# A change to a kernel

A Trainium2 kernel in raw Bass. Each change is traced through the code before it is run; then its result is given, and at the end why.

## The inputs

From the reference program:

~~~python
D_MODEL = 1024
BATCH = 1
SEQ = 128
DEPTH = 2
DEC_BATCH = 1
DEC_SEQ = 512
PAST_LEN = 128
GRID_W = 64
HEAD_DIM = 64
MIX_WIDTH = D_MODEL
GROUP_WIDTH = MIX_WIDTH // 4
N_HEADS_A = GROUP_WIDTH // HEAD_DIM
KV_HEADS_A = 2
Q_PER_KV = N_HEADS_A // KV_HEADS_A
N_HEADS_C = GROUP_WIDTH // HEAD_DIM
N_FOURIER_GROUPS = GROUP_WIDTH // HEAD_DIM
FOURIER_GROUP_DIM = HEAD_DIM
SHORT_CONV = 3
DELTA_CHUNK = 64
Q_BLOCK = 128
ROPE_THETA = 10000.0
D_FF = 2816
N_MOD = 9
EPS = 1e-6
SPLIT_SIZES = (N_HEADS_A * HEAD_DIM, KV_HEADS_A * HEAD_DIM, KV_HEADS_A * HEAD_DIM,
               GROUP_WIDTH, GROUP_WIDTH, GROUP_WIDTH,
               GROUP_WIDTH, GROUP_WIDTH, GROUP_WIDTH, GROUP_WIDTH,
               N_HEADS_C, N_HEADS_C, N_HEADS_C, N_HEADS_C,
               GROUP_WIDTH)
PROJ_WIDTH = sum(SPLIT_SIZES)
kernel_name = 'hybrid_diffusion_parallel_groups_step'
~~~

The reference program's inputs, by name, type and shape:

~~~text
x_prompt: float32 [1, 128, 1024]
x_sample: float32 [1, 512, 1024]
c: float32 [1, 1024]
cache_k: float32 [1, 2, 2, 128, 64]
cache_v: float32 [1, 2, 2, 128, 64]
state_delta: float32 [1, 2, 2, 4, 64, 64]
c_ctx: float32 [1024]
mod_w: float32 [2, 1024, 9216]
mod_b: float32 [2, 9216]
norm_ffn1: float32 [2, 1024]
norm_mix: float32 [2, 1024]
norm_ffn2: float32 [2, 1024]
ffn1_w1: float32 [2, 1024, 2816]
ffn1_w3: float32 [2, 1024, 2816]
ffn1_w2: float32 [2, 2816, 1024]
ffn2_w1: float32 [2, 1024, 2816]
ffn2_w3: float32 [2, 1024, 2816]
ffn2_w2: float32 [2, 2816, 1024]
w_in: float32 [2, 1024, 2576]
w_out: float32 [2, 1024, 1024]
q_norm: float32 [2, 64]
k_norm: float32 [2, 64]
conv_b_w: float32 [2, 3, 256]
conv_c_w: float32 [2, 3, 768]
delta_a_log: float32 [2, 2, 4]
delta_dt_bias: float32 [2, 2, 4]
delta_norm: float32 [2, 64]
final_norm: float32 [1024]
~~~

## The kernel

This version passes the check below. Parts that the changes do not touch are left out, as marked.

~~~python
from contextlib import ExitStack
import concourse.bass as bass
from concourse import mybir
F32 = mybir.dt.float32
F32R = mybir.dt.float32r
ALU = mybir.AluOpType
ACT = mybir.ActivationFunctionType
AX = mybir.AxisListType
P = 128
D = 1024
KC = D // P
DEPTH = 2
CTX, LAT = 128, 512
T = CTX + LAT
NT = T // P
# ... lines 16 to 21 left out
BLK = 256
# ... lines 23 to 27 left out
STREAMS = ((0, 0, CTX), (1, CTX, T))
HALVES = ((0, 320), (320, 640))
V_MODB, V_NORM, V_CONVB, V_CONVC, V_QN, V_KN, V_DN = 0, MODC, MODC + 24, MODC + 30, MODC + 48, MODC + 49, MODC + 50
V_ROWS = MODC + 51
C_QA, C_KA, C_VA, C_GB, C_GC, C_XB, C_QC, C_KC, C_VC, C_ZC, C_XD = 0, 2, 3, 4, 6, 8, 10, 12, 14, 16, 18
COL_ROWS = 2304
# ... lines 34 to 40 stand in the diff
T_ID, T_ONE, T_SC, T_SEL, T_HEAD = 0, 128, 256, 258, 272
T_MASK = T_HEAD
T_NEG = T_MASK + 2 * LEVELS * CELL
T_TRI = T_NEG + 256
T_SUM = T_TRI + 256
T_BC = T_SUM + 98
# ... lines 47 to 64 left out
    def __init__(self, sem, per_layer, credit=0):
        self.sem, self.per_layer, self.credit = sem, per_layer, credit
    def at(self, layer, n):
        return layer * self.per_layer + (n + self.credit)
def build(nc, a, tables, mixer_tables, outs):
    with ExitStack() as ctx:
# ... lines 71 to 73 left out
        def at(name, cols, dt=F32, offset=None):
            off = place[0] if offset is None else offset
            t = nc.alloc_sbuf_tensor_at(name, [P, cols], dt, offset=off)
            if offset is None:
                place[0] = off + (cols * 4 + 31) // 32 * 32
            made[name] = off
            return t
        xT = at("xT", KC * T)[:].rearrange("p (c t) -> p c t", c=KC)
        hh = at("hh", KC * T, F32R)[:].rearrange("p (c t) -> p c t", c=KC)
        hl = at("hl", KC * T, F32R)[:].rearrange("p (c t) -> p c t", c=KC)
# ... lines 84 to 86 left out
        PTt = at("PT", 21 * T)
        PT = PTt[:].rearrange("p (c t) -> p c t", c=21)
        pt0 = made["PT"]
        gh = at("gh", 4 * T, F32R, pt0)[:].rearrange("p (g t) -> p g t", g=4)
        gl = at("gl", 4 * T, F32R, pt0 + 4 * T * 4)[:].rearrange("p (g t) -> p g t", g=4)
# ... lines 92 to 105 left out
        def ar(name, off, cols):
            assert off + cols <= 12288
            return at(name, cols, F32, arena0 + 4 * off)[:]
        ub = ar("ub", 0, U_ALL)
        A0 = U_ALL
        sq7 = ar("sq7", A0, 7 * T).rearrange("p (c t) -> p c t", c=7)
        cv = ar("cv", A0 + 7 * T, 2 * T).rearrange("p (b t) -> p b t", b=2)
        rrow = cv
        xcs = at("xcs", 5 * 256, F32, made["hh"] + 4 * T * 4)[:].rearrange("p (t n) -> p t n", t=5)
        kall = ar("kall", A0 + 1280, T)
        vtok = ar("vtok", A0 + 1920, 6 * 128).rearrange("p (t n) -> p t n", t=6)
        pexp = ar("pexp", A0 + 2688, 2 * T).rearrange("p (b t) -> p b t", b=2)
        pTs = ar("pTs", A0 + 3968, T).rearrange("p (k n) -> p k n", k=5)
        qs = ar("qs", A0 + 4608, 256).rearrange("p (c t) -> p c t", c=2)
        ckr = ar("ckr", A0 + 4864, 128)
        kct = ar("kct", A0 + 4992, 128)
        rtmp = ar("rtmp", A0 + 5120, 512)
        def dn(name, off, d, cols):
            return ar(f"{name}{d}", d * 6144 + off, cols)
        dd = []
        for d in range(2):
# ... lines 127 to 139 stand in the diff
            return 6 + d
        def half(b):
            return slice(CELL * b, CELL * b + CELL)
        def delta_tiles(i):
            return (slice(0, P), slice(0, P)) if i == 0 else (slice(i * P, (i + 1) * P), slice((NT - i) * P, (NT - i + 1) * P))
        oC = PT[:, 0:2, :]
# ... lines 146 to 149 left out
        Sctx = PT[:, 2, 0:512].rearrange("p (d c n) -> p d c n", d=2, c=2)
        Slat = PT[:, 3, 0:512].rearrange("p (d c n) -> p d c n", d=2, c=2)
# ... lines 152 to 155 left out
        mraw = [PTt[:, 12 * T + 2048 * m:12 * T + 2048 * (m + 1)].rearrange("p (k n) -> p k n", k=KC) for m in range(2)]
        mrow = PTt[:, 12 * T + 4096:12 * T + 5120].rearrange("p (m n) -> p m n", m=2)
# ... lines 158 to 164 left out
        mask = lambda d, lv: tcol(T_MASK + (d * LEVELS + lv) * CELL, CELL)
# ... lines 166 to 168 left out
        def bank(b, n=512, at=0):
            return ps_all[:, b * 512 + at:b * 512 + at + n]
        def pair(q):
            return ps_all[:, q * 1024 + 192:q * 1024 + 832]
        def cells(b, at, n=1):
            v = ps_all[:, b * 512:(b + 2) * 512].rearrange("p (k x) -> p k x", k=2)[:, :, at:at + 128 * n]
            return v.rearrange("p k (j x) -> p j k x", j=n)
# ... lines 176 to 213 left out
        pv_used = ev("pv_used", 10)
        f1_done, f1_used, f2_done, f_hi, f_lo = (ev(n, 2) for n in ("f1_done", "f1_used", "f2_done", "f_hi", "f_lo"))
        e_rows, rows_ready, e_ln = ev("e_rows", 1), ev("rows_ready", 1), ev("e_ln", 1)
        sp_x = ev("sp_x", 1)
        gt_done, gt_used, gc_done, gc_ready, gexp_ready, gcol_ready = (ev(n, 1) for n in ("gt_done", "gt_used", "gc_done", "gc_ready", "gexp_ready", "gcol_ready"))
        gr_done, gr_used, kv_done, kv_used = ev("gr_done", 1), ev("gr_used", 1), ev("kv_done", 4), ev("kv_used", 4)
# ... lines 220 to 227 stand in the diff
        fin_x, fin_t, fin_e = S("fin_x"), S("fin_t"), S("fin_e")
        block = ctx.enter_context(nc.Block())
        xrow = PTt[:, 0:NT * D].rearrange("p (t n) -> p t n", t=NT)
        fin_row = PTt[:, NT * D:2 * NT * D].rearrange("p (t n) -> p t n", t=NT)
        def raw_view(s, c, kind):
            if kind == "heads":
# ... lines 234 to 246 left out
        def _(sp):
# ... lines 248 to 276 left out
            for l in range(DEPTH):
# ... lines 278 to 294 left out
                for j in range(4):
# ... lines 296 to 298 left out
                    cols = wout[:, j * BLK:(j + 1) * BLK]
                    sp.wait_ge(raw_free[s].sem, raw_free[s].at(l, use))
                    for c in range(2):
                        sp.dma_start(r[:, c, :], cols[0:256, :].rearrange("(g c q) n -> c g q n", g=2, c=2)[c]).then_inc(raw_full[s], 16)
                    sp.dma_start(r[:, 2:8, :], cols.rearrange("(k p) n -> p k n", p=P)[:, 2:8, :]).then_inc(raw_full[s], 16)
# ... lines 304 to 312 left out
        def _(pool):
# ... lines 314 to 316 left out
            pool.drain().then_inc(vec_zero, 1)
# ... lines 318 to 322 left out
            pool.drain().then_inc(vec_zero, 1)
            def sums(l, st):
                for c in range(1, KC - 1):
                    pool.wait_ge(sq_ready.sem, sq_ready.at(l, 8 * st + c + 1))
                    pool.tensor_tensor(ssum, sqr[:, 0, :] if c == 1 else ssum, sqr[:, c % 2, :], ALU.add).then_inc(sum_ready.sem, 1)
                    pool.drain()
# ... lines 329 to 355 left out
            for l in range(DEPTH):
# ... lines 357 to 385 left out
                pool.drain().then_inc(oz_ready.sem, 1)
# ... lines 387 to 392 left out
                def masked(i, lv):
                    for d in range(2):
                        b, e = dd[d], dv[d]
                        if lv == 1:
                            pool.wait_ge(e["lt"].sem, e["lt"].at(l, i + 1))
                        if lv < 2 and i:
                            pool.wait_ge(e["y"].sem, e["y"].at(l, LEVELS * (i - 1) + (5 if lv else 4)))
                        if lv == 2:
                            pool.wait_ge(e["tt"].sem, e["tt"].at(l, TT_TILE * i + 2))
                        if lv >= 3:
                            pool.wait_ge(e["y"].sem, e["y"].at(l, LEVELS * i + lv - 2))
                        pool.tensor_tensor(b["B0" if lv % 2 == 0 else "B1"], b["LT"][i % 2],
                                           mask(d, lv).rearrange("p (o n) -> p o n", o=1).to_broadcast([P, 4, CELL]),
                                           ALU.mult).then_inc(e["bm"].sem, 1)
                for i in range(NT):
                    for lv in (1, 0, 2, 3, 4, 5):
                        masked(i, lv)
                    if i == 1:
                        for d in range(2):
                            pool.wait_ge(dv[d]["ose"].sem, dv[d]["ose"].at(l, 1))
                        settle(pool)
                        for c in range(2):
                            for g in range(2):
                                pool.dma_start(outs[4][0, one, :, 2 * c + g].rearrange("o d k v -> (o k) d v"),
                                               Sctx[64 * g:64 * g + 64, :, c, 64 * g:64 * g + 64]).then_inc(st_out.sem, 16)
# ... lines 418 to 423 left out
        def _(pe):
            def fp32(out, lhsT, rhs, start=True, stop=True, loose=False):
                return pe.matmul(out, lhsT, rhs, start=start, stop=stop, skip_group_check=loose)
# ... lines 427 to 551 left out
            for l in range(DEPTH):
# ... lines 553 to 628 left out
                for n, c in enumerate((C_QA, C_QA + 1, C_KA)):
                    fp32(bank((2, 3, 6)[n]), tcol(T_ROT), PT[:, c, CTX:T]).then_inc(rot_done.sem, 1)
# ... lines 631 to 689 left out
                for k, (chunk) in enumerate((C_KC, C_KC + 1, C_VC, C_VC + 1)):
# ... lines 691 to 709 left out
                h2 = lambda b: bank(b, 256).rearrange("p (c t) -> p c t", c=2)
                def in_cells(b, at, lhsT, rhs):
                    for h, g in QUADS:
                        r = half(g)
                        mm = fp32(cell(b, at, h, r), lhsT[r, h, :], rhs(r, h))
                    return mm
                def broadcasts(i, d):
                    e, cols = dv[d], delta_tiles(i)[d]
                    if d == 1:
                        pe.wait_ge(dv[0]["lt"].sem, dv[0]["lt"].at(l, i + 1))
                    elif i:
                        for o in range(2):
                            pe.wait_ge(dv[o]["tt"].sem, dv[o]["tt"].at(l, TT_TILE * (i - 1) + 1))
                    for h in range(4):
                        r = 4 * d + h
                        fp32(bank(0, P, P * h), ident[0:8, r:r + 1].to_broadcast([8, P]), gcr[:, cols])
                    for c in range(2):
                        sel = tb[0:8, T_BC + 128 * (2 * d + c):T_BC + 128 * (2 * d + c) + 128]
                        fp32(bank(1, 128, 128 * c), sel, er[:, cols])
                        mm = fp32(bank(1, 128, 256 + 128 * c), sel, PS[0:8, cols])
                    mm.then_inc(e["bcast"].sem, 1)
                def grams(i, d):
                    b, e, cols = dd[d], dv[d], delta_tiles(i)[d]
                    pe.wait_ge(e["diff"].sem, e["diff"].at(l, i + 1))
                    pe.wait_ge(e["staged"].sem, e["staged"].at(l, i + 1))
                    for h in range(4):
                        g, c = 64 * (h % 2), h // 2
                        kT = PT[g:g + 64, C_KC + c, cols]
                        fp32(bank(h % 2, P, c * P), kT, PT[g:g + 64, C_QC + c, cols])
                        mm = fp32(bank(h % 2, P, 256 + c * P), kT, b["kbT"][g:g + 64, c, :])
                    mm.then_inc(e["gram"].sem, 1)
                def first_turn(i):
                    pe.wait_ge(dv[1]["lt"].sem, dv[1]["lt"].at(l, i + 1))
                    for d in range(2):
                        b, e = dd[d], dv[d]
                        pe.wait_ge(e["bm"].sem, e["bm"].at(l, LEVELS * i + 2))
                        mm = in_cells(0, 128 * d, b["B0"], lambda r, h: idc[r, :])
                    mm.then_inc(dv[1]["b1"].sem, 1)
                def levels(i):
                    for lv in range(1, LEVELS):
                        for d in range(2):
# ... lines 751 to 762 stand in the diff
                            if lv == 1:
# ... lines 764 to 770 stand in the diff
                            pe.wait_ge(dv[d]["ose"].sem, dv[d]["ose"].at(l, i))
# ... lines 772 to 815 stand in the diff
                            for g in range(2):
                                fp32(h2(out_bank(d))[64 * g:64 * g + 64, c, :], b["vnew"][:, c, 64 * g:64 * g + 64], AQ[:, 2 * c + g, :],
                                     False, True, loose=True)
                        for c in range(2):
                            mm = fp32(bank(out_bank(d), 128, 256 + 128 * c), b["kdec"][:, c, :], b["vnew"][:, c, :])
                        mm.then_inc(e["os"].sem, 1)
                for d in range(2):
                    broadcasts(0, d)
                    grams(0, d)
# ... lines 825 to 832 stand in the diff
                    u = 4 + c
                    if start:
                        pe.wait_ge(split_full[u].sem, split_full[u].at(l, UN_MIX + 4))
                        pe.wait_ge(acc_used.sem, acc_used.at(l, ACC_OUT + c - 1))
                    return chunk_product(2 + c, u, [(k, k) for k in ks], rhs=h_rhs, start=start, stop=not start)
                head_norm_rows(1, 2)
# ... lines 839 to 865 left out
        def _(act):
            def hi_part(l, s, c, use, un_use, kind, extra=0):
# ... lines 868 to 870 left out
                act.copy(un_view(un[u][0], kind), raw_view(s, c, kind)).then_inc(hi_done[u].sem, 1)
# ... lines 872 to 886 left out
            def modulation(l, n):
                act.wait_ge(mod_free[1].sem, mod_free[1].at(l, 2 * n + 2))
                act.wait_ge(mcol_done.sem, mcol_done.at(l, n))
                act.copy(mrow, mod_rows).then_inc(mrow_ready.sem, 1)
            def feed_forward(l, f, ahead=None):
                ub_ = [0] * 6 if f == 0 else [un_ff2(u) for u in range(6)]
                rb_ = RAW_FF1 if f == 0 else RAW_FF2
                def hi_w13(i, c):
                    for s in range(2):
                        hi_part(l, s, c, rb_ + i, ub_[2 * s + c] + i, "cols", f * OUT_BLOCKS[s])
# ... lines 897 to 900 left out
                def chunk(i, c, more, q=0, mod=False):
# ... lines 902 to 907 left out
                    act.copy(gh[:, bass.ds(2 * (i % 2) + c, 1), :].rearrange("p o t -> p (o t)"), gf[:, c, :]).then_inc(gh_ready.sem, 1)
# ... lines 909 to 935 left out
            for n in range(0, 10, 2):
                act.wait_ge(xt_done, n + 1)
                t, q = n // 2, n % 2
                act.copy(xT[:, 4 * q:4 * q + 4, t * P:(t + 1) * P], bank(n % 4).rearrange("p (c t) -> p c t", c=4)).then_inc(xt_used, 1)
# ... lines 940 to 952 left out
            for l in range(DEPTH):
# ... lines 954 to 956 left out
                def evac(q, c, s, use):
                    u = 2 * s + c
                    act.wait_ge(unit_done[u].sem, unit_done[u].at(l, UN_MIX + use + 1))
                    act.copy(PT[:, bass.ds(q, 1), :].rearrange("p o t -> p (o t)"), pair(2 + c)).then_inc(acc_used.sem, 1)
# ... lines 961 to 971 left out
                act.copy(PS[0:64, :], pair(2)[0:64, :]).then_inc(acc_used.sem, 1)
                act.drain().then_inc(acc_used.sem, 1)
                act.drain().then_inc(proj_done.sem, 1)
                def fourier_features(c):
# ... lines 976 to 978 left out
                    act.copy(xcs, ps_all[:, 2816:4096].rearrange("p (t n) -> p t n", t=5)).then_inc(f1_used.sem, 1)
                def fourier_tokens(c):
                    act.wait_ge(f2_done.sem, f2_done.at(l, c + 1))
                    act.copy(hh[:, 6 + c, :].rearrange("p (t n) -> p t n", t=5), tiles5(4)).then_inc(f_hi.sem, 1)
                for n in range(3):
                    act.activation(sq7[:, n, :], PT[:, NORMS[n], :], ACT.Square)
                for n in range(6):
                    act.wait_ge(cv_ready.sem, cv_ready.at(l, n + 1))
                    act.activation(PT[:, C_QC + n, :], cv[:, n % 2, :], ACT.Silu).then_inc(cv_used.sem, 1)
                    if n < 4:
                        act.drain()
                        sq = act.activation(sq7[:, NORMS.index(C_QC + n), :], PT[:, C_QC + n, :], ACT.Square)
# ... lines 991 to 996 left out
                act.drain()
# ... lines 998 to 1002 left out
                act.copy(hh[:, 2:4, :], PT[:, C_GB:C_GB + 2, :]).then_inc(ob_hi.sem, 1)
                fourier_tokens(1)
                act.wait_ge(tr_done.sem, tr_done.at(l, 1))
                act.copy(vtok[:, 1:5, :], bank(0).rearrange("p (t n) -> p t n", t=4))
                act.copy(vtok[:, 5, :], bank(1, 128))
                act.copy(kct, bank(1, 128, 128))
                act.copy(kall[:, 0:P], bank(1, 128, 256)).then_inc(tr_used.sem, 1)
                def attend(n, latent, part="whole"):
                    w = T if latent else P
# ... lines 1012 to 1016 left out
                    def out(k):
                        act.wait_ge(pT_done.sem, pT_done.at(l, 4 * n + k + 1))
                        if latent:
                            act.copy(pTs, tiles5(4)).then_inc(pT_used.sem, 1)
                        else:
                            act.copy(pTs[:, 0, :], tiles5(4)[:, 0, :]).then_inc(pT_used.sem, 1)
# ... lines 1023 to 1044 left out
                act.drain()
                act.activation(PT[32:40, 9, :], PT[32:40, 9, :], ACT.Exp, scale=-1.0)
                act.drain()
                act.activation(PT[32:40, 9, :], PT[32:40, 9, :], ACT.Ln, bias=ones[32:40, 0:1]).then_inc(e_ln.sem, 1)
                for k in range(4):
                    act.wait_ge(kv_done.sem, kv_done.at(l, k + 1))
                    act.copy((ktok, vtokc)[k // 2][:, k % 2], tiles5((4, 6)[k % 2])).then_inc(kv_used.sem, 1)
# ... lines 1052 to 1056 left out
                act.copy(gcr.rearrange("p (t n) -> p t n", t=5), tiles5(2)[0:8])
                act.activation(er.rearrange("p (t n) -> p t n", t=5), tiles5(2)[0:8], ACT.Exp).then_inc(gr_used.sem, 1)
                def decay(i, d):
                    b, e = dd[d], dv[d]
                    act.wait_ge(e["diff"].sem, e["diff"].at(l, i + 1))
                    act.activation(b["E"], b["E"], ACT.Exp).then_inc(e["decay"].sem, 1)
                def levels(i):
                    for lv in range(1, LEVELS):
                        for d in range(2):
                            b, e = dd[d], dv[d]
                            act.wait_ge(e["y"].sem, e["y"].at(l, LEVELS * i + lv))
# ... lines 1068 to 1098 stand in the diff
                act.wait_ge(nr_done.sem, nr_done.at(l, 2))
                act.activation(PT[0:14, 9, :], pair(0)[0:14, :], ACT.Sqrt, bias=tb[0:14, T_SC + 1:T_SC + 2],
                               scale=1.0 / HEAD).then_inc(nq_ready.sem, 1)
                act.wait_ge(oc_gate.sem, oc_gate.at(l, 1))
                act.copy(hh[:, 4:6, :], oC).then_inc(oc_hi.sem, 1)
                for j in range(1, 4):
# ... lines 1105 to 1116 left out
        def _(ve):
            def lo_part(l, s, c, un_use, kind, frees):
                u = 2 * s + c
                ve.wait_ge(hi_done[u].sem, hi_done[u].at(l, un_use + 1))
                ve.tensor_tensor(un_view(un[u][1], kind), raw_view(s, c, kind), un_view(un[u][0], kind).bitcast(F32),
                                 ALU.subtract).then_inc(split_full[u].sem, 1)
                if frees:
                    ve.drain().then_inc(raw_free[s].sem, 1)
            def inverse_roots(l, st):
# ... lines 1126 to 1128 left out
                ve.drain()
# ... lines 1130 to 1135 left out
            def modulation_ready(l, st):
                gain = lcol[l][:, V_NORM + 8 * st:V_NORM + 8 * st + 8].rearrange("p (c o) -> p c o", o=1).to_broadcast([P, KC, 2])
                ve.scalar_tensor_tensor(mA[:, st], mods[l][:, 24 * st + 8:24 * st + 16, :], 1.0, gain, ALU.add, ALU.mult)
            def norm(l, st):
                def scaled(c):
                    for s, lo, hi in STREAMS:
                        i = ve.scalar_tensor_tensor(t1[:, c % 2, lo:hi], xT[:, c, lo:hi], mA[:, st, c, s:s + 1], ssum[:, lo:hi],
                                                    ALU.mult, ALU.mult)
# ... lines 1144 to 1146 left out
                for c in range(KC):
                    ve.wait_ge(hh_ready.sem, hh_ready.at(l, 8 * st + c + 1))
                    for s, lo, hi in STREAMS:
                        i = ve.scalar_tensor_tensor(hl[:, c, lo:hi], t1[:, c % 2, lo:hi], mods[l][:, 24 * st + c, s:s + 1],
                                                    hh[:, c, lo:hi].bitcast(F32), ALU.add, ALU.subtract)
                    i.then_inc(h_ready.sem, 1)
                    if c + 2 < KC:
                        ve.drain()
                        scaled(c + 2)
            def residual(l, o, q, gate_chunk):
                for s, lo, hi in STREAMS:
                    i = ve.scalar_tensor_tensor(xT[:, o, lo:hi], pair(q)[:, lo:hi], mods[l][:, gate_chunk + o, s:s + 1],
                                                xT[:, o, lo:hi], ALU.mult, ALU.add)
                i.then_inc(acc_used.sem, 1)
            def feed_forward(l, f, ahead=None):
                ub_ = [0] * 6 if f == 0 else [un_ff2(u) for u in range(6)]
                st = 0 if f == 0 else 2
                def lo_w13(i, c):
                    for s in range(2):
                        lo_part(l, s, c, ub_[2 * s + c] + i, "cols", c == 1)
# ... lines 1167 to 1169 left out
                def gated(i, c, q=1):
# ... lines 1171 to 1173 left out
                    ve.scalar_tensor_tensor(gf[:, c, :], pair(q), 0.5, sil[:, c, :], ALU.mult, ALU.mult).then_inc(gf_ready.sem, 1)
                def gated_lo(i, c):
# ... lines 1176 to 1178 left out
                    ve.tensor_tensor(gl[:, g, :].rearrange("p o t -> p (o t)"), gf[:, c, :],
                                     gh[:, g, :].rearrange("p o t -> p (o t)").bitcast(F32), ALU.subtract).then_inc(g_ready.sem, 1)
# ... lines 1181 to 1190 left out
                def step(i, more, mod=False):
# ... lines 1192 to 1198 left out
                    def between(o):
                        if o == 0 and mod:
                            modulation(ml, i + (first - 1))
                            ve.drain()
# ... lines 1203 to 1217 left out
                if f == 0 or l + 1 < DEPTH:
                    ve.drain()
                    modulation_ready(l + f, 1 - f)
                    ve.drain()
# ... lines 1222 to 1236 left out
            ve.drain().then_inc(x_ready, 1)
            for c in range(1, KC - 1):
                ve.wait_ge(sq_ready.sem, sq_ready.at(0, c + 1))
                ve.tensor_tensor(ssum, sqr[:, 0, :] if c == 1 else ssum, sqr[:, c % 2, :], ALU.add).then_inc(sum_ready.sem, 1)
                ve.drain()
# ... lines 1242 to 1247 left out
            ve.drain()
# ... lines 1249 to 1252 left out
            ve.drain()
            modulation_ready(0, 0)
            ve.drain()
            inverse_roots(0, 0)
            for l in range(DEPTH):
# ... lines 1258 to 1272 left out
                def conv(dst, src, w):
                    ve.tensor_scalar(dst, src, vcol[:, w(1):w(1) + 1], None, ALU.mult)
                    ve.drain()
                    for _, lo, hi in STREAMS:
                        ve.scalar_tensor_tensor(dst[:, lo + 1:hi], src[:, lo:hi - 1], vcol[:, w(0):w(0) + 1], dst[:, lo + 1:hi], ALU.mult, ALU.add)
                    ve.drain()
# ... lines 1279 to 1281 left out
                def fourier_lo(c):
                    ve.wait_ge(f_hi.sem, f_hi.at(l, c + 1))
                    ve.tensor_tensor(hl[:, 6 + c, :].rearrange("p (t n) -> p t n", t=5), tiles5(4),
                                     hh[:, 6 + c, :].rearrange("p (t n) -> p t n", t=5).bitcast(F32), ALU.subtract).then_inc(f_lo.sem, 1)
                for n in range(6):
                    if n >= 2:
                        ve.wait_ge(cv_used.sem, cv_used.at(l, n - 1))
                    conv(cv[:, n % 2, :], PT[:, C_QC + n, :], lambda j, n=n: V_CONVC + 6 * j + n).then_inc(cv_ready.sem, 1)
                for c in range(2):
# ... lines 1291 to 1293 left out
                    ve.drain()
                    conv(PT[:, C_GC + c, :], PT[:, C_XB + c, :], lambda j, c=c: V_CONVB + 2 * j + c)
                    ve.drain()
# ... lines 1297 to 1300 left out
                for n, c in enumerate(NORMS):
                    ve.wait_ge(bc_done.sem, bc_done.at(l, n + 1))
                    if n < 3:
                        v = V_QN if n < 2 else V_KN
                        i = ve.scalar_tensor_tensor(PT[:, c, :], PT[:, c, :], vcol[:, v:v + 1], pair(n % 2), ALU.mult, ALU.mult)
                    else:
                        i = ve.tensor_tensor(PT[:, c, :], PT[:, c, :], pair(n % 2), ALU.mult)
                    i.then_inc(bc_used.sem, 1)
                ve.wait_ge(ob_hi.sem, ob_hi.at(l, 1))
                ve.tensor_tensor(hl[:, 2:4, :], PT[:, C_GB:C_GB + 2, :], hh[:, 2:4, :].bitcast(F32), ALU.subtract)
                fourier_lo(1)
                ve.wait_ge(mt_in.sem, mt_in.at(l, 80))
                for n, c in enumerate((C_QA, C_QA + 1, C_KA)):
                    ve.wait_ge(rot_done.sem, rot_done.at(l, n + 1))
                    ve.tensor_tensor(rtmp, bank((2, 3, 6)[n]), ub[:, U_SIN:U_SIN + 512], ALU.mult)
                    ve.tensor_tensor(PT[:, c, CTX:T], PT[:, c, CTX:T], ub[:, U_COS:U_COS + 512], ALU.mult)
                    ve.drain()
                    i = ve.tensor_tensor(kall[:, CTX:T] if c == C_KA else PT[:, c, CTX:T], PT[:, c, CTX:T], rtmp, ALU.add)
                    ve.drain()
                ve.drain().then_inc(roped.sem, 1)
                def attend(n, t, latent, part="whole"):
                    w = T if latent else P
                    def queries(t):
                        ve.tensor_copy(qs, PT[:, C_QA:C_QA + 2, bass.ds(t * P, P)]).then_inc(qs_ready.sem, 1)
                    def peak(k, n=n):
                        j = 4 * (k % 2)
                        ve.wait_ge(s_done.sem, s_done.at(l, 4 * n + k + 1))
                        ve.tensor_reduce(ast[:, j:j + 1], pair(k % 2)[:, 0:w], AX.X, ALU.max)
                        ve.drain()
                        ve.tensor_scalar(ast[:, j + 1:j + 2], ast[:, j:j + 1], -HEAD ** -0.5, None, ALU.mult).then_inc(nmax_ready.sem, 1)
                    def scale(k):
# ... lines 1332 to 1334 left out
                        ve.drain()
                        ve.tensor_scalar(pexp[:, k % 2, 0:w], pexp[:, k % 2, 0:w], ast[:, j + 3:j + 4], None, ALU.mult).then_inc(p_ready.sem, 1)
                    def heads_out(c):
# ... lines 1338 to 1341 left out
                        ve.drain()
                        ve.tensor_tensor(hl[:, c, bass.ds(t * P, P)], o, hs.bitcast(F32), ALU.subtract).then_inc(pv_used.sem, 1)
# ... lines 1344 to 1368 left out
                ve.drain()
# ... lines 1370 to 1372 left out
                ve.drain()
                ve.tensor_scalar(PS[32:40, :], PS[32:40, :], adt[32:40, 2:3], -1.0, ALU.mult, ALU.mult).then_inc(rows_ready.sem, 1)
# ... lines 1375 to 1379 left out
                ve.drain()
                ve.tensor_tensor(gk(G_T), bank(1, 40, 40).rearrange("p (t e) -> p t e", t=NT), gk(G_GC), ALU.subtract)
                ve.drain()
                ve.tensor_scalar(gk(G_T), gk(G_T), 0.0, None, ALU.min).then_inc(gc_ready.sem, 1)
                ve.wait_ge(gexp_ready.sem, gexp_ready.at(l, 1))
                ve.tensor_tensor(gk(G_BG), gk(G_BETA), gk(G_EG), ALU.mult)
                ve.drain().then_inc(gcol_ready.sem, 1)
# ... lines 1387 to 1392 left out
                hx = lambda x: x.rearrange("p (k g) t -> p k (g t)", k=2)
                cg = lambda x: x.rearrange("p (c g) t -> p c g t", c=2)
                def tile(i, d):
                    return 0 if i == 0 else (i, NT - i)[d]
                def col(k, i, d, h, p0=0, p1=P):
                    at = 40 * k + 8 * tile(i, d) + 4 * d + h
                    return gsm[p0:p1, at:at + 1]
                def staging(i, d):
                    b, e, cols = dd[d], dv[d], delta_tiles(i)[d]
                    ve.wait_ge(e["bcast"].sem, e["bcast"].at(l, i + 1))
                    for h in range(4):
                        w = ve.scalar_tensor_tensor(b["E"][:, h, :], bank(0, P, P * h), col(G_GC, i, d, h), negm(d), ALU.subtract, ALU.min)
# ... lines 1405 to 1417 stand in the diff
                    r, o = half(d), half(1 - d)
                    ve.tensor_tensor(cg(b["X"][i % 2])[r], gram[r, 1, :, :, o], cg(b["E"])[r, :, :, o], ALU.mult).then_inc(e["lt"].sem, 1)
                def first_inverse(i):
                    for d in range(2):
                        b, e = dd[d], dv[d]
                        ve.wait_ge(dv[1]["b1"].sem, dv[1]["b1"].at(l, i + 1))
                        ve.tensor_tensor(b["TJ"][:, 0].rearrange("p (k g) t -> p k g t", k=2), id4.rearrange("p (k g) t -> p k g t", k=2),
                                         cells(0, 128 * d)[:, 0].rearrange("p k (g t) -> p k g t", g=2), ALU.subtract).then_inc(e["tt"].sem, 1)
                        ve.tensor_tensor(b["TJ"][:, 1], id4, b["B0"], ALU.subtract).then_inc(e["tt"].sem, 1)
                def scaled_keys(i):
                    for d in range(2):
                        b, e, t = dd[d], dv[d], tile(i, d)
                        for src, k, dst in ((ktok, G_BG, "kbg"), (vtokc, G_BETA, "vb"), (ktok, G_KD, "kdec")):
                            g = gk(k)[:, t, 4 * d:4 * d + 4].rearrange("p (c g u) -> p c g u", c=2, g=2)
                            w = ve.tensor_tensor(b[dst].rearrange("p c (g n) -> p c g n", g=2),
                                                 src[:, :, t, :].rearrange("p c (g n) -> p c g n", g=2),
                                                 g.to_broadcast([P, 2, 2, HEAD]), ALU.mult)
                        w.then_inc(e["kb"].sem, 1)
                def levels(i):
                    for lv in range(1, LEVELS):
                        for d in range(2):
                            b, e = dd[d], dv[d]
                            z = inverse_bank(d)
                            ve.wait_ge(e["p1"].sem, e["p1"].at(l, LEVELS * i + lv))
                            if lv < LEVELS - 1:
# ... lines 1443 to 1449 stand in the diff
                                                         b["TJ"][r, 1].rearrange("p (k g) t -> p k g t", k=2),
                                                         cells(z, 256)[r, 0].rearrange("p k (g t) -> p k g t", g=2), ALU.subtract)
# ... lines 1452 to 1457 stand in the diff
                        e, cols = dv[d], delta_tiles(i)[d]
                        ve.wait_ge(e["os"].sem, e["os"].at(l, i + 1))
                        ve.tensor_tensor(oC[:, :, cols], oC[:, :, cols], bank(out_bank(d), 256).rearrange("p (c t) -> p c t", c=2), ALU.add)
                        for c in range(2):
                            for g in range(2):
                                r = slice(64 * g, 64 * g + 64)
                                sv = St[r, d, c, r]
                                w = ve.scalar_tensor_tensor(sv, sv, col(G_EGL, i, d, 2 * c + g, 64 * g, 64 * g + 64),
                                                            bank(out_bank(d), 64, 256 + 128 * c + 64 * g)[r, :],
                                                            ALU.mult, ALU.add)
                        w.then_inc(e["ose"].sem, 1)
                        ve.drain()
# ... lines 1470 to 1481 stand in the diff
                ve.wait_ge(nq_ready.sem, nq_ready.at(l, 2))
                ve.reciprocal(PT[0:14, 8, :], PT[0:14, 9, :]).then_inc(nrow_ready.sem, 1)
                for c in range(2):
                    ve.wait_ge(bc_done.sem, bc_done.at(l, 8 + c))
                    ve.scalar_tensor_tensor(oC[:, c, :], oC[:, c, :], vcol[:, V_DN:V_DN + 1], pair(c % 2), ALU.mult, ALU.mult).then_inc(bc_used.sem, 1)
                ve.drain()
                ve.tensor_tensor(oC, oC, PT[:, C_ZC:C_ZC + 2, :], ALU.mult).then_inc(oc_gate.sem, 1)
                ve.wait_ge(oc_hi.sem, oc_hi.at(l, 1))
                ve.tensor_tensor(hl[:, 4:6, :], oC, hh[:, 4:6, :].bitcast(F32), ALU.subtract).then_inc(oc_lo.sem, 1)
                for j in range(1, 4):
                    s, use = (2, 0, 1, 2)[j], (3, 4, 4, 4)[j]
                    for c in range(2):
                        lo_part(l, s, c, UN_MIX + (use - 1 if 2 * s + c == 3 else use), "cols", c == 1)
# ... lines 1495 to 1500 left out
                ve.drain()
# ... lines 1502 to 1504 left out
            for c in range(KC):
                ve.scalar_tensor_tensor(xT[:, c, :], xT[:, c, :], fcol[:, c:c + 1], ssum, ALU.mult, ALU.mult).then_inc(fin_x, 1)
# ... lines 1507 to 1518 left out
def _tables():
# ... lines 1520 to 1525 left out
    for lv in range(LEVELS):
        n = 2 ** lv
        m = (((i // (2 * n)) == (j // (2 * n))) & (j // n % 2 == 0) & (i // n % 2 == 1))[0:CELL, 0:CELL]
        for d, v in enumerate((m, m.T)):
            at = T_MASK + (d * LEVELS + lv) * CELL
# ... lines 1531 to 1581 left out
def kernel(**inputs):
# ... lines 1583 to 1591 left out
    for name, value in zip(("tables", "mixer_tables"), _tables()):
        arrays[name] = value
        extra.append(nc.dram_tensor(name, value.shape, F32, kind="ExternalInput").ap())
# ... lines 1595 to 1598 left out
~~~

## The check

Each version is built for the chip and then run in the instruction-level simulator with its race detector on. The run must end, and the outputs must be finite and agree with the reference within bounds. A version can fail by a data race, a semaphore race, a deadlock, NaN or inf, wrong values, a read of memory that it has not written, or a refusal by the build. The simulator fills memory that was never written with NaN and refuses most reads of bytes that still belong to an earlier tile.

## Change 1, to the kernel above

~~~diff
--- before.py
+++ after.py
@@ -34,7 +34,7 @@
 COL_XD = 2320
 LEVELS = 6
 TT_TILE = LEVELS + 2
-YE_TILE = LEVELS + 1
+YE_TILE = LEVELS
 CELL = 64
 QUADS = ((0, 0), (2, 1), (1, 0), (3, 1), (2, 0), (0, 1), (3, 0), (1, 1))
 NORMS = (C_QA, C_QA + 1, C_KA, C_KC, C_KC + 1, C_QC, C_QC + 1)
@@ -127,13 +127,14 @@
             f4 = lambda n, o: dn(n, o, d, 512).rearrange("p (h t) -> p h t", h=4)
             f2 = lambda n, o: dn(n, o, d, 256).rearrange("p (c t) -> p c t", c=2)
             fc = lambda n, o: dn(n, o, d, 256).rearrange("p (h t) -> p h t", h=4)
-            spare = PTt[:, (C_VC, C_XD)[d] * T:(C_VC, C_XD)[d] * T + 512].rearrange("p (h t) -> p h t", h=4)
-            dd.append(dict(E=f4("dE", 0), AQ=(f4("dAQ", 512), spare), LT=(fc("dLTa", 1024), fc("dLTb", 1280)),
+            spare = PTt[:, (C_VC, C_XD)[d] * T:(C_VC, C_XD)[d] * T + 1280]
+            a3 = lambda n: spare[:, n:n + 512].rearrange("p (h t) -> p h t", h=4)
+            dd.append(dict(E=f4("dE", 0), AQ=(f4("dAQ", 512), a3(0), a3(512)), W=fc("dW", 3840), LT=(fc("dLTa", 1024), fc("dLTb", 1280)),
                            X=(fc("dXa", 1536), fc("dXb", 1792)), B0=fc("dB0", 2048), B1=fc("dB1", 2304), Y=fc("dY", 2560),
                            TJ=dn("dTJ", 2816, d, 512).rearrange("p (j h t) -> p j h t", j=2, h=4), TF=f4("dTF", 3328),
                            kbg=f2("dkbg", 4096), vb=f2("dvb", 4352),
                            kdec=f2("dkdec", 4608), nwT=f2("dnwT", 4864), vnew=f2("dvnew", 5120),
-                           qg=(f2("dqg", 5376), f2("dqh", 5888)), kbT=f2("dkbT", 5632)))
+                           qg=(f2("dqg", 5376), f2("dqh", 5888), spare[:, 1024:1280].rearrange("p (c t) -> p c t", c=2)), kbT=f2("dkbT", 5632)))
         def inverse_bank(d):
             return 2 + 2 * d
         def out_bank(d):
@@ -220,8 +221,8 @@
         oz_ready = ev("oz_ready", 1)
         dv = [dict((n, ev(f"{n}{d}", k * NT)) for n, k in (
             ("bcast", 1), ("diff", 1), ("decay", 1), ("staged", 1), ("gram", 1), ("lt", 1), ("bm", LEVELS), ("b1", 1), ("tt", TT_TILE),
-            ("y", LEVELS), ("ye", YE_TILE), ("p1", LEVELS), ("kb", 1),
-            ("wt", 1), ("wte", 1), ("vn", 1), ("vne", 1), ("os", 1), ("ose", 1))) for d in range(2)]
+            ("y", LEVELS), ("ye", YE_TILE), ("p1", LEVELS - 1), ("kb", 1),
+            ("wt", 2), ("wte", 2), ("vn", 1), ("vne", 1), ("os", 1), ("ose", 1))) for d in range(2)]
         st_out = ev("st_out", 16 * 4)
         oc_ready, oc_gate, oc_hi, oc_lo = ev("oc_ready", 1), ev("oc_gate", 1), ev("oc_hi", 1), ev("oc_lo", 1)
         kv_out = ev("kv_out", 32)
@@ -751,12 +752,8 @@
                             b, e = dd[d], dv[d]
                             pe.wait_ge(e["bm"].sem, e["bm"].at(l, LEVELS * i + lv + 1))
                             pe.wait_ge(e["tt"].sem, e["tt"].at(l, TT_TILE * i + (lv + 1 if lv > 1 else 1)))
-                            if lv == 1 and i:
-                                pe.wait_ge(e["vne"].sem, e["vne"].at(l, i))
                             in_cells(inverse_bank(d), 0, b["B0" if lv % 2 == 0 else "B1"],
                                      lambda r, h: b["TJ"][r, 0, h, :]).then_inc(e["y"].sem, 1)
-                        if i + 1 < NT and lv < 5:
-                            (broadcasts if lv % 2 else grams)(i + 1, lv // 3)
                         for d in range(2):
                             b, e = dd[d], dv[d]
                             pe.wait_ge(e["ye"].sem, e["ye"].at(l, YE_TILE * i + lv))
@@ -764,7 +761,11 @@
                                 pe.wait_ge(e["tt"].sem, e["tt"].at(l, TT_TILE * i + 2))
                             in_cells(inverse_bank(d), 128, b["TJ"][:, 1], lambda r, h: b["Y"][r, h, :])
                             in_cells(inverse_bank(d), 256, b["Y"], lambda r, h: b["TJ"][r, 1, h, :]).then_inc(e["p1"].sem, 1)
-                def join(i):
+                        if i + 1 < NT and lv < 5:
+                            (broadcasts if lv % 2 else grams)(i + 1, lv // 3)
+                        if i and lv < 5:
+                            (corner, keys_in, new_values, state_out)[lv - 1](i - 1)
+                def cross(i):
                     for d in range(2):
                         pe.wait_ge(dv[d]["tt"].sem, dv[d]["tt"].at(l, TT_TILE * i + TT_TILE - 1))
                         if i:
@@ -772,44 +773,44 @@
                     for h in range(4):
                         for d in range(2):
                             mm = fp32(bank(out_bank(d), CELL, 256 + CELL * h)[half(1 - d), :],
-                                      dd[d]["X"][i % 2][half(d), h, :], dd[d]["TJ"][half(d), 0, h, :])
+                                      dd[d]["X"][i % 2][half(d), h, :], dd[d]["W"][half(d), h, :])
                             if h == 3:
                                 mm.then_inc(dv[d]["y"].sem, 1)
+                def corner(i):
                     for d in range(2):
                         pe.wait_ge(dv[d]["tt"].sem, dv[d]["tt"].at(l, TT_TILE * i + TT_TILE))
                         pe.wait_ge(dv[d]["ye"].sem, dv[d]["ye"].at(l, YE_TILE * i + LEVELS))
                     for h in range(4):
                         for d in range(2):
                             mm = fp32(bank(out_bank(d), CELL, CELL * h)[half(d), :],
-                                      dd[d]["Y"][half(1 - d), h, :], dd[d]["TF"][half(1 - d), h, half(1 - d)])
+                                      dd[d]["W"][half(1 - d), h, :], dd[d]["TF"][half(1 - d), h, half(1 - d)])
                             if h == 3:
-                                mm.then_inc(dv[d]["p1"].sem, 1)
-                def state_step(i):
+                                mm.then_inc(dv[d]["wt"].sem, 1)
+                def keys_in(i):
+                    for d in range(2):
+                        b, e = dd[d], dv[d]
+                        pe.wait_ge(e["kb"].sem, e["kb"].at(l, i + 1))
+                        pe.wait_ge(e["wte"].sem, e["wte"].at(l, 2 * i + 1))
+                        for h in range(4):
+                            g, c = 64 * (h % 2), h // 2
+                            mm = fp32(h2(out_bank(d))[g:g + 64, c, :], b["kbg"][:, c, g:g + 64], b["TF"][:, h, :])
+                        mm.then_inc(e["wt"].sem, 1)
+                def new_values(i):
                     St = Slat if i else Sctx
                     for d in range(2):
                         b, e = dd[d], dv[d]
-                        pe.wait_ge(e["kb"].sem, e["kb"].at(l, i + 1))
-                        pe.wait_ge(e["ye"].sem, e["ye"].at(l, YE_TILE * i + YE_TILE))
-                        if i + 1 < NT:
-                            pe.wait_ge(dv[1]["lt"].sem, dv[1]["lt"].at(l, i + 2))
-                        for h in range(4):
-                            g, c = 64 * (h % 2), h // 2
-                            mm = fp32(h2(d)[g:g + 64, c, :], b["kbg"][:, c, g:g + 64], b["TF"][:, h, :])
-                        mm.then_inc(e["wt"].sem, 1)
+                        pe.wait_ge(e["wte"].sem, e["wte"].at(l, 2 * i + 2))
+                        for c in range(2):
+                            fp32(bank(out_bank(d), 128, 256 + 128 * c), b["nwT"][:, c, :], St[:, d, c, :])
+                            for g in range(2):
+                                mm = fp32(bank(out_bank(d), 64, 256 + 128 * c + 64 * g), b["TF"][:, 2 * c + g, :], b["vb"][:, c, 64 * g:64 * g + 64],
+                                          False, True, loose=True)
+                        mm.then_inc(e["vn"].sem, 1)
+                def state_out(i):
+                    St = Slat if i else Sctx
                     for d in range(2):
                         b, e = dd[d], dv[d]
-                        pe.wait_ge(e["wte"].sem, e["wte"].at(l, i + 1))
-                        for c in range(2):
-                            fp32(h2(inverse_bank(d))[:, c, :], b["nwT"][:, c, :], St[:, d, c, :])
-                            for g in range(2):
-                                mm = fp32(bank(inverse_bank(d), 64, 128 * c + 64 * g), b["TF"][:, 2 * c + g, :], b["vb"][:, c, 64 * g:64 * g + 64],
-                                          False, True, loose=True)
-                        mm.then_inc(e["vn"].sem, 1)
-                    if i + 1 < NT:
-                        first_turn(i + 1)
-                    for d in range(2):
-                        b, e = dd[d], dv[d]
-                        qg, AQ = b["qg"][i % 2], b["AQ"][i % 2]
+                        qg, AQ = b["qg"][i % 3], b["AQ"][i % 3]
                         pe.wait_ge(e["vne"].sem, e["vne"].at(l, i + 1))
                         for c in range(2):
                             fp32(h2(out_bank(d))[:, c, :], St[:, d, c, :], qg[:, c, :])
@@ -825,8 +826,13 @@
                 first_turn(0)
                 for i in range(NT):
                     levels(i)
-                    join(i)
-                    state_step(i)
+                    if i + 1 < NT:
+                        first_turn(i + 1)
+                    cross(i)
+                corner(NT - 1)
+                keys_in(NT - 1)
+                new_values(NT - 1)
+                state_out(NT - 1)
                 for d in range(2):
                     pe.wait_ge(dv[d]["ose"].sem, dv[d]["ose"].at(l, NT))
                 def first_out(c, ks, start):
@@ -1068,31 +1074,37 @@
                             act.copy(b["Y"].rearrange("p (k g) t -> p k (g t)", k=2), cells(inverse_bank(d), 0)[:, 0]).then_inc(e["ye"].sem, 1)
                         if i + 1 < NT and lv in (2, 4):
                             decay(i + 1, lv // 4)
-                def join(i):
-                    hc = lambda x: x.rearrange("p (h t) -> p h t", h=4)
+                        if i and lv < 4:
+                            (corner, keys_in, new_values)[lv - 1](i - 1)
+                hc = lambda x: x.rearrange("p (h t) -> p h t", h=4)
+                def cross(i):
                     for d in range(2):
                         b, e = dd[d], dv[d]
                         act.wait_ge(e["y"].sem, e["y"].at(l, LEVELS * i + LEVELS))
-                        act.copy(b["Y"][half(1 - d)], hc(bank(out_bank(d), 256, 256)[half(1 - d), :])).then_inc(e["ye"].sem, 1)
+                        act.copy(b["W"][half(1 - d)], hc(bank(out_bank(d), 256, 256)[half(1 - d), :])).then_inc(e["ye"].sem, 1)
+                def corner(i):
                     for d in range(2):
                         b, e = dd[d], dv[d]
-                        act.wait_ge(e["p1"].sem, e["p1"].at(l, LEVELS * i + LEVELS))
-                        act.mul(b["TF"][half(d), :, half(1 - d)], hc(bank(out_bank(d), 256)[half(d), :]), -1.0).then_inc(e["ye"].sem, 1)
-                def state_step(i):
+                        act.wait_ge(e["wt"].sem, e["wt"].at(l, 2 * i + 1))
+                        act.mul(b["TF"][half(d), :, half(1 - d)], hc(bank(out_bank(d), 256)[half(d), :]), -1.0).then_inc(e["wte"].sem, 1)
+                def keys_in(i):
                     for d in range(2):
                         b, e = dd[d], dv[d]
-                        act.wait_ge(e["wt"].sem, e["wt"].at(l, i + 1))
-                        act.mul(b["nwT"], bank(d, 256).rearrange("p (c t) -> p c t", c=2), -1.0).then_inc(e["wte"].sem, 1)
+                        act.wait_ge(e["wt"].sem, e["wt"].at(l, 2 * i + 2))
+                        act.mul(b["nwT"], bank(out_bank(d), 256).rearrange("p (c t) -> p c t", c=2), -1.0).then_inc(e["wte"].sem, 1)
+                def new_values(i):
                     for d in range(2):
                         b, e = dd[d], dv[d]
                         act.wait_ge(e["vn"].sem, e["vn"].at(l, i + 1))
-                        act.copy(b["vnew"], bank(inverse_bank(d), 256).rearrange("p (c t) -> p c t", c=2)).then_inc(e["vne"].sem, 1)
+                        act.copy(b["vnew"], bank(out_bank(d), 256, 256).rearrange("p (c t) -> p c t", c=2)).then_inc(e["vne"].sem, 1)
                 for d in range(2):
                     decay(0, d)
                 for i in range(NT):
                     levels(i)
-                    join(i)
-                    state_step(i)
+                    cross(i)
+                corner(NT - 1)
+                keys_in(NT - 1)
+                new_values(NT - 1)
                 act.wait_ge(oc_ready.sem, oc_ready.at(l, 1))
                 act.activation(PT[:, 4:6, :], oC, ACT.Square).then_inc(sq7_ready.sem, 1)
                 hi_cols(2, 3, 3, extra=1)
@@ -1405,13 +1417,13 @@
                     w.then_inc(e["diff"].sem, 1)
                     bb = bank(1).rearrange("p (k c t) -> p k c t", k=2, c=2)
                     ve.tensor_tensor(b["kbT"], bb[:, 1], PT[:, C_KC:C_KC + 2, cols], ALU.mult)
-                    ve.tensor_tensor(b["qg"][i % 2], bb[:, 0], PT[:, C_QC:C_QC + 2, cols], ALU.mult).then_inc(e["staged"].sem, 1)
+                    ve.tensor_tensor(b["qg"][i % 3], bb[:, 0], PT[:, C_QC:C_QC + 2, cols], ALU.mult).then_inc(e["staged"].sem, 1)
                 def products(i, d):
                     b, e = dd[d], dv[d]
                     ve.wait_ge(e["decay"].sem, e["decay"].at(l, i + 1))
                     ve.wait_ge(e["gram"].sem, e["gram"].at(l, i + 1))
                     gram = ps_all[:, 0:1024].rearrange("p (g k c t) -> p k c g t", g=2, k=2, c=2)
-                    ve.tensor_tensor(cg(b["AQ"][i % 2]), gram[:, 0], cg(b["E"]), ALU.mult)
+                    ve.tensor_tensor(cg(b["AQ"][i % 3]), gram[:, 0], cg(b["E"]), ALU.mult)
                     for g in range(2):
                         r = half(g)
                         ve.tensor_tensor(cg(b["LT"][i % 2])[r], gram[r, 1, :, :, r], cg(b["E"])[r, :, :, r], ALU.mult)
@@ -1443,7 +1455,7 @@
                                 tj = b["TJ"].rearrange("p j (k g) t -> p j k (g t)", k=2)
                                 ve.tensor_tensor(tj, tj, cells(z, 128, 2), ALU.subtract).then_inc(e["tt"].sem, 1)
                             else:
-                                ve.tensor_tensor(hx(b["TJ"][:, 0]), hx(b["TJ"][:, 0]), cells(z, 128)[:, 0], ALU.subtract).then_inc(e["tt"].sem, 1)
+                                ve.tensor_tensor(hx(b["W"][half(d)]), hx(b["TJ"][half(d), 0]), cells(z, 128)[half(d), 0], ALU.subtract).then_inc(e["tt"].sem, 1)
                                 for g in range(2):
                                     r = half(g)
                                     w = ve.tensor_tensor(b["TF"][r, :, r].rearrange("p (k g) t -> p k g t", k=2),
@@ -1452,6 +1464,8 @@
                                 w.then_inc(e["tt"].sem, 1)
                         if i + 1 < NT and lv < 5:
                             (staging if lv % 2 else products)(i + 1, lv // 3)
+                        if i and lv == 4:
+                            state_step(i - 1)
                 def state_step(i):
                     St = Slat if i else Sctx
                     for d in range(2):
@@ -1470,12 +1484,12 @@
                 for d in range(2):
                     staging(0, d)
                     products(0, d)
+                first_inverse(0)
                 for i in range(NT):
-                    first_inverse(i)
-                    if i:
-                        state_step(i - 1)
+                    levels(i)
+                    if i + 1 < NT:
+                        first_inverse(i + 1)
                     scaled_keys(i)
-                    levels(i)
                 state_step(NT - 1)
                 ve.drain().then_inc(oc_ready.sem, 1)
                 lo_cols(2, 3)
~~~

### Trace

1. The diff, hunk by hunk:
 - Constants: `YE_TILE` goes from 7 to 6.
 - Buffers: `AQ` and `qg` get three copies, with `spare` widened to 1280 columns; a new `W` at offset 3840 of each direction's arena.
 - Events: `p1` goes from `LEVELS` to `LEVELS - 1` per tile; `wt` and `wte` go from 1 to 2.
 - PE `levels`: the `vne` wait is dropped, broadcasts/grams move after the products, and `corner, keys_in, new_values, state_out` of tile i-1 run inside levels 1 to 4 of tile i. `join` and `state_step` split into `cross`, `corner`, `keys_in`, `new_values`, `state_out`; results land in `out_bank(d)` (banks 6 and 7). The corner increment moves from `p1` to `wt`.
 - PE driver: `first_turn(i + 1)` comes before `cross(i)`, with a tail for the last tile.
 - ACT: the same split; `corner` waits on `wt` and increments `wte`.
 - VE: indices `% 3`; level 5 writes `W` instead of `TJ`; `state_step(i - 1)` after level 4; `first_inverse(i + 1)` after `levels(i)`.

2. Space for `W` and `spare`. `TF` covers 3328 to 3840, `W` 3840 to 4096, and `kbg` starts at 4096, so the ranges abut without overlap. `spare` starts at chunk 14 or 18 and takes 1280 = 2 * 640 columns, that is chunks 14 and 15 or 18 and 19. `PT` has 21 chunks, so both fit. Inside it, a3(0) is 0:512, a3(512) is 512:1024 and the third `qg` is 1024:1280. Closed.

3. Count of `ye` per tile and direction: ACT `levels` gives 5, `cross` gives 1, total 6 = new `YE_TILE`. PE level waits use `YE_TILE * i + lv`, and corner waits `YE_TILE * i + LEVELS`, the sixth, which is `cross`'s copy. Consistent.

4. Count of `y`: five from `levels`, one from `cross`, total 6 = `LEVELS`. ACT level waits `LEVELS * i + lv` and `cross` waits `LEVELS * i + LEVELS`. The pool's waits `LEVELS * (i - 1) + 5` or `+ 4` name levels 5 and 4 of the tile before. Consistent.

5. Count of `tt`: `first_inverse` 2, levels 1 to 4 one each, level 5 two, total 8 = `TT_TILE`. `W`'s write is the seventh, which `cross` awaits; the `TF` write is the eighth, which `corner` awaits. Consistent.

6. Count of `wt` and `wte`: `corner` and `keys_in` give one each on PE, and ACT answers one each. The waits `2 * i + 1` and `2 * i + 2` agree with a per-tile constant of 2.

7. Count of `p1`. The remaining increment is `in_cells(inverse_bank(d), 256, b["Y"], ...).then_inc(e["p1"].sem, 1)`, once per level and direction for lv = 1 to 5, so 5 per tile. The old corner's `mm.then_inc(dv[d]["p1"].sem, 1)` became `wt`. The event now has `LEVELS - 1` per tile, 25 per layer. Does the reader follow? The VE line, outside every hunk, is `ve.wait_ge(e["p1"].sem, e["p1"].at(l, LEVELS * i + lv))`. It still strides by 6. With layer 0 and zero credit:
 - i = 0: waits 1 to 5, increments 1 to 5: met.
 - i = 1, lv = 1: wait 7. Tile 0 left `p1` at 5, and PE's level 1 of tile 1 makes it 6.
 - i = 4, lv = 5: wait 29, while the whole layer produces 25.

8. Can PE raise `p1` from 6 to 7 without VE passing level 1 of tile 1? After its level-1 product PE issues `broadcasts(2, 0)`, whose wait is `tt` >= 8 * 1 + 1 = 9 for both directions, given by `first_inverse(1)`. Then `corner(0)` needs `tt` >= 8 and `ye` >= 6, both already there. Next is level 2: `pe.wait_ge(e["tt"].sem, e["tt"].at(l, TT_TILE * i + (lv + 1 if lv > 1 else 1)))` asks for 8 + 3 = 11. `first_inverse(1)` brings `tt` to 10, and the eleventh is VE's level-1 update of `TJ`, behind the wait for 7. So PE waits for `tt` 11 and VE waits for `p1` 7. Each direction has its own pair, and d = 0 already blocks VE.

9. Can another engine supply either one? In the printed delta code `p1` is incremented only on PE in `levels`, and `tt` only on VE. Pool's `masked(1, 2)` needs `tt` >= 10, is satisfied, and raises `bm`, which breaks nothing. ACT's level 2 waits for `y` 8, which PE's level 2 must give, so ACT stops as well. The cycle stays closed.

10. Does execution get as far as this wait? Tile 0 on PE: levels 1 to 5 run against matching counts. `broadcasts(1, 0)` now follows `p1` of level 1; VE's staging after level 1 waits for `bcast` 2, and PE reaches that without needing VE again. `grams(1, 0)` at level 2 waits for `diff` and `staged`, from VE after level 1. ACT's `decay(1, 0)` follows at level 2, and VE's `products(1, 0)` comes after its level 2. Levels 3 and 4 repeat this for d = 1. `first_turn(1)` waits for `lt` 2, given at VE level 4, and for `bm` 8, whose pool waits are `lt` 2 and `y` 5 and 4. `first_inverse(1)` then has `b1` 2. `cross(0)` follows with `tt` 7. All of these are met, so the wait for 7 is reached.

11. Could a race be met earlier? `first_inverse(1)` overwrites `TJ`; VE has by then passed `p1` 5 for both directions, after PE's last `TJ` read, and `cross` now reads `W`. `first_turn(1)` writes the two banks 0 and 1, whose readers in `products(1, ...)` are covered by the `lt` wait; `broadcasts(2, 0)` rewrites them only after `tt` 9 of both directions, the `first_inverse` reads. `cross(0)` puts its result in `out_bank`, and `corner(0)` waits for both directions' `ye` 6 before writing that bank, so PE and ACT do not meet on one bank and quadrant, the collision that the Trainium skill's PSUM page warns of. `W` is written by VE on half(d) and by ACT on the other half, and each is read behind `tt` 7 or `ye` 6. No earlier fault appears.

12. The later tiles' triple buffers, `state_step` placement and last-tile tail lie beyond the stall: VE stops before level 1 of tile 1 has updated anything. On every schedule the unmet `p1` wait comes first, in layer 0. The stride of 6 against five increments per tile forecasts a deadlock.

Verdict before the run: it deadlocks (chance of passing: 2 in 100).

### Result

The version failed with a data race.

~~~text
RaceCondition: Single-core race (core 0)
WRITE(dTJ0_107) without proper synchronization with prior op READ(dTJ0_107) which is DVE instruction #633, but this WRITE is only synchronized with DVE instructions through #632.
Prior Instruction I-14744 : DVE TensorTensor wait:S[p10]>=5 out=[dt.float32@dW0_99_set:[[256, 64], [1, 256]]] in=[dt.float32@dTJ0_107_set:[[512, 64], [1, 256]], dt.float32@ps_set+1152:[[4096, 64], [512, 2], [1, 128]]] op=AluOpType.subtract  update:S[tt0]++1
Current Instruction I-14752 : DVE TensorTensor wait:S[b11]>=2 out=[dt.float32@dTJ0_107_set:[[512, 128], [1, 256]]] in=[dt.float32@tb_70_set+2674:[[2738, 128], [0, 2], [0, 2], [1, 64]], dt.float32@ps_set:[[4096, 128], [512, 2], [1, 128]]] op=AluOpType.subtract  update:S[tt0]++1
~~~

## Trying a fix

The message names two DVE instructions. I-14744, waiting for `p10` >= 5, is tile 0's level-5 write of `dW0`, which reads `dTJ0`. I-14752, waiting for `b11` >= 2, is `first_inverse(1)` overwriting `dTJ0`; its ordering reaches only #632, not the read #633. The change moved `first_turn(i + 1)` ahead of `cross(i)`, whose `tt` 7 wait would have ordered that read, so `b1` no longer proves it finished. Step 11 covered only PE's reads. A repair must finish VE's own `TJ` reads, in both directions and halves, before `first_inverse(i + 1)`: one drain does so and keeps the new PE order. Behind it, steps 7 and 8 hold: five `p1` increments per tile, but a wait striding by 6. That stride becomes `LEVELS - 1`.

~~~diff
--- before.py
+++ after.py
@@ -1451,5 +1451,5 @@
                             b, e = dd[d], dv[d]
                             z = inverse_bank(d)
-                            ve.wait_ge(e["p1"].sem, e["p1"].at(l, LEVELS * i + lv))
+                            ve.wait_ge(e["p1"].sem, e["p1"].at(l, (LEVELS - 1) * i + lv))
                             if lv < LEVELS - 1:
                                 tj = b["TJ"].rearrange("p j (k g) t -> p j k (g t)", k=2)
@@ -1489,4 +1489,5 @@
                     levels(i)
                     if i + 1 < NT:
+                        ve.drain()
                         first_inverse(i + 1)
                     scaled_keys(i)
~~~

The drain stands between every level-5 read of `TJ` and both directions' overwrites, as drains do elsewhere on VE. With stride five the waits run from 1 to 25 and match PE's increments, so tile 1 can update `TJ`. The drain needs nothing from another engine and adds no cycle. The remaining risk is a fault in tiles 1 to 4: `out_bank` reuse, the widened `spare`, or a left-out user of those columns. Their printed waits appear complete. Chance of passing: 84 in 100.

The patched version passed the check.

The run confirms both edits together; the `p1` stride was not tested alone, and the patched version was not run on a chip. The drain cures the race and keeps PE's new order. It gives up only the overlap of VE's level-5 operations with the next `first_inverse`. A VE wait for the eighth `tt` of tile i, in each direction, could stand there instead. The forecast's "from 1 to 25" holds for layer 0; layer 1 runs on to 50.

## Why change 1 failed

The rule that decides the case comes from the message: a later write by a DVE instruction must be synchronized with an earlier DVE instruction's read, and for such a pair queue order does not count in this check.

Before the change PE gave `b1` only behind `join`'s waits for `tt` 7 and 8. The second fault's rule: a wait for one given increment of every tile must stride by the increments per tile.

Harm on a chip is unclear: the Trainium skill's PSUM page calls the Vector queue strict FIFO.

The trace in hindsight. Step 11 went wrong. It cleared `TJ` because "VE has by then passed `p1` 5 for both directions, after PE's last `TJ` read". VE's own level-5 reads start after that wait, in the `W` line and, through `b["TJ"][r, 1]`, in the `TF` writes. Following `b1` back through `first_turn` shows `lt` and `bm` but no `tt` 7 or 8.

Step 12's "on every schedule" falls with it: the race is met at `first_inverse(1)`, which VE issues right after `levels(0)` and before the wait for 7. The run therefore stops short of that wait, so the close of step 10, "so the wait for 7 is reached", was false for it as well. The `p1` count of step 7 holds as arithmetic, and the patched version no longer has the mismatch. That deadlock alone was not run.

To carry over. When a change moves the signal that stands between an engine's reads of a buffer and that same engine's overwrite of it, follow the wait between them back through the other engine and check that it covers the last of those reads, not only the other engine's.
